# Two-layer trunk: convolution mixer, gated recurrence and two feed-forward blocks

A Trainium2 kernel in Tile, and a series of changes to it. Each change is traced through the code, then its result is given.

The kernel carries a 1024 by 1024 residual in eight DRAM tiles `hd[k]` and passes it through a convolution mixer, a feed-forward block, a gated recurrence and a second feed-forward block. In `gemm_steps` and `Up.product` TensorE multiplies values split into high and low `F32R` parts, three matmuls per step, into `[P, H]` PSUM tiles that take four banks under tag `g` and four under tag `m`. ScalarE and VectorE drain those banks into SBUF, which holds among others 72 `act` slots, three `tmp` slots, two `nacc` slots, and the weight tags `wraw`, `wh` and `wl`. Weights arrive by DMA from the sync queue, and some results go back to `hd` by accumulating DMAs from GpSimd. Tile supplies the semaphores, and slots of a tag pass on in the order in which the code first writes its tiles.

## The inputs

The reference program's inputs, by name, type and shape:

~~~text
x: float32 [1, 1024, 1024]
norm_mix_g: float32 [2, 1024]
norm_ffn_g: float32 [2, 1024]
final_g: float32 [1024]
cp_w_in: float32 [1, 1024, 1536]
cp_dw_w: float32 [1, 31, 512]
cp_dw_b: float32 [1, 512]
cp_ln_g: float32 [1, 512]
cp_ln_b: float32 [1, 512]
cp_pool_w: float32 [1, 4, 128, 128]
cp_pool_scale: float32 [1, 512]
cp_w_out: float32 [1, 1024, 1024]
hg_w_in: float32 [1, 1024, 4096]
hg_lb_logits: float32 [2, 1024]
hg_gn_g: float32 [1, 1024]
hg_w_out: float32 [1, 1024, 1024]
ffn_w1: float32 [2, 1024, 2816]
ffn_w3: float32 [2, 1024, 2816]
ffn_w2: float32 [2, 2816, 1024]
~~~

## The kernel

This version passes the check below. Parts that the changes do not touch are left out, as marked.

~~~python
from contextlib import ExitStack, nullcontext
import numpy as np
import concourse.bass as bass
import concourse.tile as tile
from concourse import mybir
from concourse._compat import with_exitstack
F32 = mybir.dt.float32
F32R = mybir.dt.float32r
I32 = mybir.dt.int32
U8 = mybir.dt.uint8
AF = mybir.ActivationFunctionType
ALU = mybir.AluOpType
AX = mybir.AxisListType
P = 128
T = 1024
D = 1024
KT = D // P
H = 512
NH = T // H
DCONV = 512
CW = 31
NC4 = DCONV // P
PAD = 32
HEADS = 8
EPS = 1e-6
PH = 4
PG = P // PH
PT = T // PH
PS = (CW - 2 + PH) // PH + 1
RSQRT_MAGIC = float(0x5F3759DF)
R_MIX, R_FFN, R_DWB, R_LNG, R_LNB, R_PSC, R_GN, R_LB, R_FIN, R_END = 0, 16, 32, 36, 40, 44, 48, 56, 72, 80
@with_exitstack
def trunk(ctx: ExitStack, tc: tile.TileContext, a, out):
    nc = tc.nc
    PSUM = bass.MemoryType.PSUM
    const = ctx.enter_context(tc.tile_pool(name="const", bufs=1))
    dram = ctx.enter_context(tc.tile_pool(name="dram", bufs=1, space=bass.MemoryType.DRAM))
    actp = ctx.enter_context(tc.tile_pool(name="actp", bufs=1))
    psg = ctx.enter_context(tc.tile_pool(name="psg", bufs=4, space=PSUM))
    psm = ctx.enter_context(tc.tile_pool(name="psm", bufs=4, space=PSUM))
    nacc = ctx.enter_context(tc.tile_pool(name="nacc", bufs=3))
    wpool = ctx.enter_context(tc.tile_pool(name="wpool", bufs=1))
    NACT, NRAW, NSPLIT = 72, 2, 3
    HI = 1_000_000
    def gbank(name):
        return psg.tile([P, H], F32, tag="g", name=name)
    def mbank(name):
        return psm.tile([P, H], F32, tag="m", name=name)
    def act(name):
        return actp.tile([P, H], F32R, tag="act", name=name, bufs=NACT)
    def f32(t):
        return t.bitcast(F32)
    ident = const.tile([P, P], F32, name="ident")
    prow = actp.tile([P, H], F32, tag="act", name="prow", bufs=NACT)[:R_END, :P]
    dwrow = actp.tile([P, H], F32, tag="act", name="dwrow", bufs=NACT)[:CW * NC4, :P]
    masks = const.tile([P, 9, 64], U8, name="masks")
# ... lines 57 to 60 left out
    ones_r = const.tile([P, P], F32R, name="ones")
    ones = f32(ones_r)
    nc.scalar.activation(ones_r, ident, AF.Identity, scale=0.0, bias=1.0)
    prm = const.tile([P, R_END], F32, name="prm")
    lb = const.tile([P, HEADS], F32, name="lb")
    oml = const.tile([P, HEADS], F32, name="oml")
    def setup_params():
        pt = mbank("pt_prm")
        nc.tensor.transpose(pt[:, :R_END], prow, ident[:R_END, :R_END])
        nc.vector.tensor_copy(prm, pt[:, :R_END])
    def setup_taps(dww):
        pw = mbank("pt_dww")
        nc.tensor.transpose(pw[:, :CW * NC4], dwrow, ident[:CW * NC4, :CW * NC4])
        nc.vector.tensor_copy(dww.rearrange("p j c -> p (j c)"), pw[:, :CW * NC4])
    def setup_lower_bounds():
        l0, l1 = prm[:, R_LB:R_LB + 8], prm[:, R_LB + 8:R_LB + 16]
        e = const.tile([P, 2, HEADS], F32, name="lb_e")
        m = const.tile([P, HEADS], F32, name="lb_m")
# ... lines 79 to 89 left out
    small = ctx.enter_context(tc.tile_pool(name="small", bufs=4))
    def rsqrt(v, n, name):
        y = small.tile([P, 8], F32, tag="rs_y", name=f"y_{name}")[:, :n]
        t = small.tile([P, 8], F32, tag="rs_t", name=f"t_{name}")[:, :n]
        nc.vector.tensor_scalar(y.bitcast(I32), v.bitcast(I32), -0.5, RSQRT_MAGIC, ALU.mult, ALU.add)
        for _ in range(3):
            nc.vector.scalar_tensor_tensor(t, y, -0.5, y, ALU.mult, ALU.mult)
            nc.vector.tensor_tensor(t, t, v, ALU.mult)
            nc.vector.scalar_tensor_tensor(y, t, 1.5, y, ALU.add, ALU.mult)
        return y
    def mean_rsqrt(ss, n, count, name):
        v = small.tile([P, 8], F32, tag="rs_v", name=f"v_{name}")[:, :n]
        nc.vector.tensor_scalar(v, ss, 1.0 / count, EPS, ALU.mult, ALU.add)
        return rsqrt(v, n, name)
    uid = [0]
    def sooner(n=400):
        return tc.high_priority(offset=n)
    def load(src, shape, leng=None):
        uid[0] += 1
        i, n = uid[0], shape[0] * shape[1]
        raw = wpool.tile([P, 1024], F32, tag="wraw", name=f"wr{i}", bufs=NRAW)[:, :n]
        wh = wpool.tile([P, 1024], F32R, tag="wh", name=f"wh{i}", bufs=NSPLIT)[:, :n]
        wl = wpool.tile([P, 1024], F32R, tag="wl", name=f"wl{i}", bufs=NSPLIT)[:, :n]
        nc.sync.dma_start(out=raw.rearrange("p (a b) -> p a b", a=shape[0]), in_=src)
        nc.scalar.copy(wh, raw)
        (leng or nc.vector).tensor_tensor(wl, raw, f32(wh), ALU.subtract)
        v = lambda t: t.rearrange("p (a b) -> p a b", a=shape[0])
        return v(wh), v(wl)
    def cols(w, m0, nm=1, k0=0, nk=None):
        nk = nk or w.shape[0] // P
        return w[k0 * P:(k0 + nk) * P, m0 * P:(m0 + nm) * P].rearrange("(a p) b -> p a b", p=P), (nk, nm * P)
    last_product = []
    def gemm_steps(ps, w, mo, xs):
        wh, wl = w
        for k, (xh, xl) in enumerate(xs):
            lh, ll = wh[:, k, mo * P:(mo + 1) * P], wl[:, k, mo * P:(mo + 1) * P]
            with tc.issue_after(last_product[0]) if k == 0 and last_product else nullcontext():
                nc.tensor.matmul(ps, lh, xh, start=k == 0, stop=False)
            nc.tensor.matmul(ps, lh, xl, start=False, stop=False)
            mm = nc.tensor.matmul(ps, ll, xh, start=False, stop=k == len(xs) - 1)
            yield
        last_product[:] = [mm.ins]
    def gemm(*args):
        for _ in gemm_steps(*args):
            pass
    def split(src, name, scale=None):
        hi, lo = act(f"{name}h"), act(f"{name}l")
        if scale is None:
            nc.scalar.copy(hi, src)
            nc.vector.tensor_tensor(lo, src, f32(hi), ALU.subtract)
        else:
            nc.scalar.activation(hi, src, AF.Copy, scale=scale)
            nc.vector.scalar_tensor_tensor(lo, src, scale, f32(hi), ALU.mult, ALU.subtract)
        return hi, lo
    hd = [dram.tile([P, T], F32, name=f"hd{k}") for k in range(KT)]
    def staged(name):
        return actp.tile([P, H], F32, tag="act", name=name, bufs=NACT)
    def temp(name):
        return nacc.tile([P, H], F32, tag="tmp", name=name)
    def broadcast(y, name, room, bank=mbank):
        yh = small.tile([P, 4], F32R, tag="bc_h", name=f"yh_{name}")
        yl = small.tile([P, 4], F32, tag="bc_l", name=f"yl_{name}")
        nc.vector.tensor_copy(yh, y)
        nc.vector.tensor_tensor(yl, y, f32(yh), ALU.subtract)
        bc = bank(f"bc_{name}")
        for i, v in enumerate((f32(yh), yl)):
            dg = room(f"dg{i}_{name}").bitcast(F32R)
            nc.vector.tensor_tensor(dg.rearrange("p (t q) -> p t q", q=P), ident.unsqueeze(1).to_broadcast([P, 4, P]),
                                    v.unsqueeze(2).to_broadcast([P, 4, P]), ALU.mult)
            nc.tensor.matmul(bc, ones_r, dg, start=i == 0, stop=i == 1)
        return bc
    class Norm:
        def __init__(self, name, grow, last=False):
            self.name, self.grow, self.last = name, grow, last
            self.acc = [None] * NH
            self.xs = [[None] * KT for _ in range(NH)]
        def squares(self, k, hf, h, t0=0, n=H):
            t = slice(t0, t0 + n)
            if k == 0:
                if t0 == 0:
                    self.acc[hf] = nacc.tile([P, H], F32, tag="nacc", name=f"nacc_{self.name}{hf}", bufs=2)
                nc.scalar.activation(self.acc[hf][:, t], h[:, t], AF.Square)
            else:
                sq = temp(f"sq_{self.name}{k}_{hf}_{t0}")[:, :n]
                nc.scalar.activation(sq, h[:, t], AF.Square)
                acc = self.acc[hf][:, t]
                (nc.vector if self.last else nc.gpsimd).tensor_tensor(acc, acc, sq, ALU.add)
        def gain(self, k):
            return prm[:, self.grow + k:self.grow + k + 1]
        def gather(self, k, hf, h, t0=0, n=H):
            self.squares(k, hf, h, t0, n)
            if self.last:
                self.xs[hf][k] = h
                nc.scalar.activation(h[:, t0:t0 + n], h[:, t0:t0 + n], AF.Copy, scale=self.gain(k))
            else:
                self.xs[hf][k] = split(h, f"hn_{self.name}{k}_{hf}", scale=self.gain(k))
        def rstd(self, hf, t0=0, n=H):
            nt = n // P
            ps = mbank(f"ss_{self.name}{hf}_{t0}")
            for t in range(nt):
                o = t0 + t * P
                nc.tensor.matmul(ps[:, t:t + 1], self.acc[hf][:, o:o + P], ones[:, 0:1], start=True, stop=True)
            return mean_rsqrt(ps[:, :nt], nt, D, f"{self.name}{hf}_{t0}")
        def rows(self, hf, y, bank=mbank):
            ps = broadcast(y, f"{self.name}{hf}", staged, bank)
            bc = nacc.tile([P, H], F32, tag="nacc", name=f"bcs_{self.name}{hf}", bufs=2)
            nc.scalar.copy(bc, ps)
            return bc
    class PairNorm(Norm):
        def __init__(self, name, grow):
            super().__init__(name, grow)
            self.h = [[None] * KT for _ in range(NH)]
            self.ops = {z: [None] * (KT // 2) for z in ("b11", "b21", "b22", "t1", "t2", "t3", "t4")}
        def gather(self, k, hf, h, t0=0, n=H):
# ... lines 204 to 227 left out
            ops["b22"][i] = split(h22, f"{nm}b22_{i}", scale=go)
    def half(hf):
        return slice(hf * H, (hf + 1) * H)
    def accumulate(k, hf, ps, name):
        o = temp(f"ev_{name}{k}_{hf}")
        nc.scalar.copy(o, ps)
        nc.gpsimd.dma_start(out=hd[k][:, half(hf)], in_=o, accum_op=ALU.add)
    def fetch(k, hf, name):
        h = staged(f"h_{name}{k}_{hf}")
        nc.sync.dma_start(out=h, in_=hd[k][:, half(hf)])
        return h
    class Ahead:
        def __init__(self, name, order):
            self.name, self.order, self.got = name, list(order), {}
        def __call__(self, k, hf):
            i = self.order.index((k, hf))
            for kk in self.order[:i + 3]:
                if kk not in self.got:
                    self.got[kk] = fetch(*kk, self.name)
            return self.got[k, hf]
    def add_residual(h, ps, t0=0, n=H):
        nc.vector.tensor_tensor(h[:, t0:t0 + n], h[:, t0:t0 + n], ps, ALU.add)
    def put_back(k, hf, h, eng=nc.scalar):
        eng.dma_start(out=hd[k][:, half(hf)], in_=h)
    def layer0_mixer(norm_next):
        with tc.tile_pool(name="m0", bufs=2, reuse_waits="tile") as pool:
            xs = [[None] * KT for _ in range(NH)]
            rs, ys = [None] * NH, [None] * NH
            def load_x(hf):
                xt = []
                for t in range(4):
                    xt.append([staged(f"x{hf}_{t}_{i}") for i in range(2)])
                    for i in range(2):
                        nc.sync.dma_start(out=xt[t][i], in_=a["x"][0, hf * H + t * P:hf * H + (t + 1) * P, i * H:(i + 1) * H])
                return xt
            def squares(hf, xt):
                v = small.tile([P, 8], F32, tag="x_ss", name=f"x_ss{hf}", bufs=2)
                for t in range(4):
                    for i in range(2):
                        nc.scalar.activation(temp(f"xq{hf}_{t}_{i}"), xt[t][i], AF.Square,
                                             accum_out=v[:, 4 * i + t:4 * i + t + 1])
                return v
            def row_norms(hf, v):
                nc.vector.tensor_tensor(v[:, :4], v[:, :4], v[:, 4:], ALU.add)
                ys[hf] = mean_rsqrt(v[:, :4], 4, D, f"x{hf}")
                ps = broadcast(ys[hf], f"x{hf}", temp)
                rs[hf] = nacc.tile([P, H], F32, tag="nacc", name=f"bcs_x{hf}", bufs=2)
                nc.scalar.copy(rs[hf], ps)
            def transpose_in(hf, xt, k, bank=mbank):
                ps = bank(f"xT{hf}_{k}")
                for t in range(4):
                    o = k % 4 * P
                    nc.tensor.transpose(ps[:, t * P:(t + 1) * P], xt[t][k // 4][:, o:o + P], ident)
                return ps
            def keep(hf, k, ps):
                xs[hf][k] = split(ps, f"hn0_{k}_{hf}", scale=prm[:, R_MIX + k:R_MIX + k + 1])
            def hold(hf, k, ps):
                h = held[k, hf] = staged(f"h0_{k}_{hf}")
                if k % 2:
                    nc.vector.tensor_copy(h, ps)
                else:
                    nc.scalar.copy(h, ps)
            ats, held = [None] * NC4, {}
            def glu_tile(c):
                if c < NC4 - 1:
                    at = pool.tile([P, PAD + T], F32, tag="a", name=f"a{c}", bufs=2)
                    nc.gpsimd.memset(at[:, :PAD], 0.0)
                else:
                    at = [staged(f"a{c}_{i}") for i in range(2)]
                ats[c] = at
                return at
            def glu(at, c, wv, wg, halves=range(NH)):
                pvs = []
                for hf in halves:
                    pv = gbank(f"av{c}_{hf}")
                    gemm(pv, wv, 0, xs[hf])
                    pvs.append(pv)
                for hf, pv in zip(halves, pvs):
                    pg = gbank(f"ag{c}_{hf}")
                    gemm(pg, wg, 0, xs[hf])
                    sg = temp(f"sg{c}_{hf}")
                    nc.vector.tensor_tensor(sg, pg, rs[hf], ALU.mult)
                    nc.scalar.activation(sg, sg, AF.Sigmoid)
                    if c < NC4 - 1:
                        o = at[:, PAD + hf * H:PAD + (hf + 1) * H]
                        nc.vector.tensor_tensor(o, pv, rs[hf], ALU.mult)
                        nc.vector.tensor_tensor(o, o, sg, ALU.mult)
                        continue
                    v = temp(f"av{c}_{hf}s")
                    nc.vector.tensor_tensor(v, pv, rs[hf], ALU.mult)
                    v, sg = (x.rearrange("p (t r) -> p t r", r=PH) for x in (v, sg))
                    for i in range(2):
                        o = at[i].rearrange("p (r t) -> p t r", r=2)[:, hf * PT // 2:(hf + 1) * PT // 2, :]
                        nc.vector.tensor_tensor(o, v[:, :, 2 * i:2 * i + 2], sg[:, :, 2 * i:2 * i + 2], ALU.mult)
            w_in = a["cp_w_in"][0]
            w_out = a["cp_w_out"][0]
            with tc.high_priority(offset=2 * HI):
                x0 = load_x(0)
                setup_params()
                dww = pool.tile([P, CW, NC4], F32, name="dww", bufs=1)
                setup_taps(dww)
                wv = load(*cols(w_in, 0), leng=nc.gpsimd)
                at = glu_tile(0)
                v0 = squares(0, x0)
                pend = [(0, k, transpose_in(0, x0, k, gbank if 3 < k < 7 else mbank)) for k in range(KT)]
                wg = load(*cols(w_in, 4), leng=nc.gpsimd)
                x1 = load_x(1)
                for p in pend[:7]:
                    keep(*p)
                hold(*pend[0])
                keep(*pend[7])
                for p in pend[1:]:
                    hold(*p)
                for k in range(KT):
                    ps = transpose_in(1, x1, k)
                    keep(1, k, ps)
                    hold(1, k, ps)
                row_norms(0, v0)
                glu(at, 0, wv, wg, [0])
                row_norms(1, squares(1, x1))
                glu(at, 0, wv, wg, [1])
            for kk, h in held.items():
                put_back(*kk, h, nc.sync)
            for i in range(0, 9, 5):
                m = min(5, 9 - i)
                mrow = staged(f"mrow{i}")[:, :m * 64]
                nc.sync.dma_start(out=mrow, in_=a["c_masks"][:, i * 64:(i + m) * 64])
                nc.gpsimd.tensor_copy(masks[:, i:i + m], mrow.rearrange("p (l t) -> p l t", t=64))
            band = pool.tile([P, 2, NC4, P], F32, name="band", bufs=1)
            nc.sync.dma_start(out=band, in_=a["c_band"].rearrange("p (b g t) -> p b g t", b=2, t=P))
            bprev = pool.tile([P, NC4, 16], F32, name="bprev", bufs=1)
            nc.sync.dma_start(out=bprev, in_=a["c_bprev"].rearrange("p (g t) -> p g t", t=16))
            ybuf = [[staged(f"y{c}_{hf}") for hf in range(NH)] for c in range(NC4)]
            for y in sum(ybuf[:NC4 - 1], []):
                nc.gpsimd.memset(y[:, :1], 0.0)
            def tap(at, j, t0, n):
                o = PAD - CW + 1 + j + t0
                return at[:, o:o + n]
            def conv(c, hf):
                acc, at, t0, n = ybuf[c][hf], ats[c], hf * H, H
                for j in range(CW):
                    if j == 0:
                        nc.vector.tensor_scalar(acc, tap(at, j, t0, n), dww[:, j, c:c + 1],
                                                prm[:, R_DWB + c:R_DWB + c + 1], ALU.mult, ALU.add)
                    else:
                        nc.vector.scalar_tensor_tensor(acc, tap(at, j, t0, n), dww[:, j, c:c + 1], acc,
                                                       ALU.mult, ALU.add)
            traw = pool.tile([P, PH * PS * PH], F32, name="traw", bufs=1)
            nc.sync.dma_start(out=traw, in_=a["conv_taps"])
            taps = [pool.tile([P, PH * PS * PH], F32, name=f"taps{z}", bufs=1) for z in "hl"]
            nc.scalar.copy(taps[0].bitcast(F32R), traw)
            nc.vector.tensor_tensor(taps[1], traw, taps[0], ALU.subtract)
            diag = pool.tile([P, PG], F32, name="diag", bufs=1)
# ... lines 381 to 397 left out
            def conv_blocks(i, n):
                uid[0] += 1
                w = []
                for t, z in zip(taps, "hl"):
                    m = wpool.tile([P, 1024], F32R, tag=f"w{z}", name=f"cw{z}{i}", bufs=NSPLIT)[:, :n * P]
                    nc.gpsimd.tensor_tensor(
                        m.rearrange("p (a b) -> p a b", b=PG), diag.unsqueeze(1).to_broadcast([P, n * PH, PG]),
                        t[:, i * PH:(i + n) * PH].unsqueeze(2).to_broadcast([P, n * PH, PG]), ALU.mult)
                    w.append(m.rearrange("p (a b) -> p a b", b=P))
                return w
            def conv_by_phase(c, xq):
                bp = [staged(f"cb{i}") for i in range(2)]
                for i in range(PH * PS):
# ... lines 411 to 422 left out
                    if q % 2 and k == PS - 1:
                        nc.scalar.copy(yp, ps)
                        for qq in (q - 1, q):
                            for r in range(PH):
                                nc.sync.dma_start(out=bp[r // 2][qq * PG:(qq + 1) * PG, r % 2 * PT:(r % 2 + 1) * PT],
                                                  in_=yp[r * PG:(r + 1) * PG, qq % 2 * PT:(qq % 2 + 1) * PT])
                    if i % 8 == 7:
                        yield
                for i in range(2):
                    for hf in range(NH):
                        yv = ybuf[c][hf].rearrange("p (t r) -> p r t", r=PH)
                        bv = bp[i].rearrange("p (r t) -> p r t", r=2)[:, :, hf * PT // 2:(hf + 1) * PT // 2]
                        nc.scalar.activation(yv[:, 2 * i:2 * i + 2, :], bv, AF.Identity,
                                             bias=prm[:, R_DWB + c:R_DWB + c + 1])
                yield
            def project_a(c):
                with tc.high_priority(offset=HI):
                    wv, wg = load(*cols(w_in, c)), load(*cols(w_in, 4 + c))
                    glu(glu_tile(c), c, wv, wg)
            for hf in range(NH):
                conv(0, hf)
            project_a(1)
            for hf in range(NH):
                conv(1, hf)
            project_a(NC4 - 1)
            with tc.high_priority(offset=HI):
                xq = by_phase(NC4 - 1)
                ps_ = [[None] * NC4 for _ in range(NH)]
                us, vs = {}, {}
                def project_u(g, hf):
                    if hf == 0:
                        wu = load(*cols(w_in, 8 + g))
                        wp = pool.tile([P, P], F32, tag="wp", name=f"wp{g}", bufs=2)
                        nc.sync.dma_start(out=wp, in_=a["cp_pool_w"][0, g])
                        us["w"] = wu, wp
                    wu, wp = us["w"]
# ... lines 459 to 463 left out
                def map_u(g, hf):
                    u, wp = us[g, hf]
                    ps = mbank(f"uw{g}_{hf}")
                    for t in range(4):
                        nc.tensor.matmul(ps[:, t * P:(t + 1) * P], u[:, t * P:(t + 1) * P], wp, start=True, stop=True)
                    v = staged(f"v{g}_{hf}")
                    for t in range(4):
                        nc.scalar.activation(v[:, t * P:(t + 1) * P], ps[:, t * P:(t + 1) * P], AF.Copy,
                                             scale=ys[hf][:, t:t + 1])
                    vs[g, hf] = v
# ... lines 474 to 505 left out
            for hf in range(NH):
# ... lines 507 to 510 left out
                with tc.high_priority(offset=HI + HI // 2):
                    mu = mbank(f"mu{hf}")
                    nc.vector.tensor_tensor(ysum, ysum, ybuf[2][hf], ALU.add)
                    nc.tensor.matmul(mu, ones, ysum, start=True, stop=True)
                    ss = mbank(f"lss{hf}")
                    sqs = []
                    for c in range(NC4):
                        nc.vector.scalar_tensor_tensor(ybuf[c][hf], mu, -1.0 / DCONV, ybuf[c][hf], ALU.mult, ALU.add)
                        sq = staged(f"lsq{hf}_{c}")
                        nc.scalar.activation(sq, ybuf[c][hf], AF.Square)
                        sqs.append(sq)
                        if c:
                            nc.vector.tensor_tensor(sqs[0], sqs[0], sq, ALU.add)
                    for t in range(4):
                        nc.tensor.matmul(ss[:, t:t + 1], sqs[0][:, t * P:(t + 1) * P], ones[:, 0:1], start=True, stop=True)
                    y = mean_rsqrt(ss[:, :4], 4, DCONV, f"ln{hf}")
                    bc = broadcast(y, f"ln{hf}", staged)
                    for c in range(NC4):
                        t = staged(f"ly{hf}_{c}")
                        nc.vector.tensor_tensor(t, ybuf[c][hf], bc, ALU.mult)
                        nc.scalar.activation(t, t, AF.Silu, scale=prm[:, R_LNG + c:R_LNG + c + 1],
                                             bias=prm[:, R_LNB + c:R_LNB + c + 1])
                        as_[hf][c] = split(t, f"a{c}_{hf}")
            ahead = Ahead("oa", [(k, hf) for hf in range(NH) for k in range(KT)])
            for hf in range(NH):
                for m2 in range(4):
                    with sooner():
                        wo = load(*cols(w_out, 2 * m2, 2, 0, 4))
                    for mo in range(2):
                        h = ahead(2 * m2 + mo, hf)
                        po = gbank(f"oa{m2}_{mo}_{hf}")
                        gemm(po, wo, mo, as_[hf])
                        add_residual(h, po)
                        norm_next.gather(2 * m2 + mo, hf, h)
                        put_back(2 * m2 + mo, hf, h)
            setup_lower_bounds()
    BLOCKS = [2, 4, 4, 4, 4, 4]
    LAST_STEPS = (2, 4, 6)
    LAST_SPANS = [[(0, 0, H)], [(1, 0, H // 2)], [(1, H // 2, H // 2)]]
    def ffn(pool, layer, norm, norm_next, done=None):
        w1, w3, w2 = a["ffn_w1"][layer], a["ffn_w3"][layer], a["ffn_w2"][layer]
        nm = f"f{layer}"
        rs = [None] * NH
        hid = {}
        def wide(name):
            return pool.tile([P, T], F32, tag="su", name=name, bufs=3)
        class Up:
            def __init__(self, j, first=False, raw=None):
                self.j, self.nm, self.first = j, f"{nm}_{j}", first
                self.w, self.raw = {}, {}
                self.fetch("w1", w1, raw(f"{self.nm}w1") if raw else self.tile("wraw", "w1", NRAW))
                self.parts(self.cast(self.run(self.raw["w1"]), "a1"), 1, 2)
            def tile(self, tag, z, n):
                return wpool.tile([P, 1024], F32 if tag == "wraw" else F32R, tag=tag, name=f"{self.nm}{z}", bufs=n)
            def fetch(self, z, w, r):
                nc.sync.dma_start(out=r.rearrange("p (k b) -> p k b", b=P),
                                  in_=w[:, self.j * P:(self.j + 1) * P].rearrange("(k p) b -> p k b", p=P))
                self.raw[z] = r
            def run(self, r):
                return r.rearrange("p (k b) -> p k b", b=P)
            def cast(self, src, z, n=1024):
                h, l = (self.tile(f"w{x}", z + x, NSPLIT)[:, :n] for x in "hl")
                hv, lv = self.run(h), self.run(l)
                nc.scalar.copy(hv, src)
                nc.vector.tensor_tensor(lv, src, f32(hv), ALU.subtract)
                return hv, lv
            def parts(self, c, *products):
                for at, i in enumerate(products):
                    self.w[i] = tuple(t.rearrange("p (i two) b -> p two i b", two=2)[:, at] for t in c)
            def sums(self):
                self.fetch("w3", w3, self.tile("wraw", "w3", NRAW))
                x = pool.tile([P, 1024], F32, tag="s23", name=f"{self.nm}s23", bufs=1)
                xv = x.rearrange("p (two i b) -> p two i b", two=2, b=P)
                a1, a2 = (self.raw[z].rearrange("p (i two b) -> p two i b", two=2, b=P) for z in ("w1", "w3"))
                nc.gpsimd.tensor_tensor(xv[:, 1], a1[:, 0], a2[:, 0], ALU.subtract)
                nc.vector.tensor_tensor(a2[:, 0], a2[:, 0], a2[:, 1], ALU.add)
                nc.vector.tensor_tensor(xv[:, 0], a2[:, 0], a1[:, 0], ALU.subtract)
                c = self.cast(self.run(x), "s23")
                self.w[6], self.w[7] = (tuple(t[:, i:i + 4] for t in c) for i in (0, 4))
                self.parts(self.cast(self.run(self.raw["w3"]), "a2"), 5, 4)
                nc.vector.tensor_tensor(a1[:, 1], a1[:, 1], xv[:, 0], ALU.subtract)
                self.w[3] = self.cast(a1[:, 1], "s4", 512)
            def product(self, i):
                xs = norm.ops[("b11", "b21", "b22", "t4", "t1", "t2", "t3")[i - 1]]
                wh, wl = self.w[i]
                ps = (gbank if i % 2 else mbank)(f"{self.nm}p{i}")
                for k, (xh, xl) in enumerate(xs):
                    with tc.issue_after(last_product[0]) if k == 0 and last_product else nullcontext():
                        nc.tensor.matmul(ps, wh[:, k], xh, start=k == 0, stop=False)
                    nc.tensor.matmul(ps, wh[:, k], xl, start=False, stop=False)
                    mm = nc.tensor.matmul(ps, wl[:, k], xh, start=False, stop=k == len(xs) - 1)
                last_product[:] = [mm.ins]
                return ps
            def p1(self):
                self.r1 = (staged if self.first else temp)(f"{self.nm}p1")
                nc.scalar.copy(self.r1, self.product(1))
            def p2(self):
                if not self.first:
                    self.s = wide(f"{self.nm}s")
                self.c11 = staged(f"{self.nm}c11") if self.first else self.s[:, half(0)]
                nc.vector.tensor_tensor(self.c11, self.r1, self.product(2), ALU.add)
            def gate(self, hf, c):
                s, u = (x[:, half(hf)] for x in (self.s, self.u))
                nc.vector.tensor_tensor(s, c, rs[hf], ALU.mult)
                nc.scalar.activation(s, s, AF.Silu)
                nc.vector.tensor_tensor(u, u, rs[hf], ALU.mult)
                nc.vector.tensor_tensor(s, s, u, ALU.mult)
                hid.setdefault(self.j, []).append(split(s, f"{nm}g{self.j}_{hf}"))
            def rest(self, scales=lambda: None):
                if self.first:
                    self.s = wide(f"{self.nm}s")
                self.u = wide(f"{self.nm}u")
                u2, u3 = temp(f"{self.nm}u2"), temp(f"{self.nm}u3")
                l, r = half(0), half(1)
                nc.vector.tensor_tensor(u2, self.r1, self.product(6), ALU.add)
                nc.vector.tensor_tensor(u3, u2, self.product(7), ALU.add)
                nc.vector.tensor_tensor(self.u[:, l], u3, self.product(4), ALU.add)
                if not self.first:
                    self.gate(0, self.c11)
                p5 = self.product(5)
                nc.vector.tensor_tensor(u2, u2, p5, ALU.add)
                nc.vector.tensor_tensor(self.u[:, r], u3, p5, ALU.add)
                nc.vector.tensor_tensor(self.s[:, r], u2, self.product(3), ALU.add)
                scales()
                if self.first:
                    self.gate(0, self.c11)
                self.gate(1, self.s[:, r])
        def norms(hf):
            rs[hf] = norm.rows(hf, norm.rstd(hf), gbank)
        def scales():
            for hf in range(NH):
                norms(hf)
        with sooner():
            first = Up(0, True), Up(1, True, wide)
        for x in first:
            with sooner():
                x.p1()
        with sooner():
            first[0].sums()
        for x in first:
            x.p2()
        first[0].rest(scales)
        first[1].sums()
        first[1].rest()
        j0 = 0
        pending = iter(())
        for b, nb in enumerate(BLOCKS):
            for j in range(j0, j0 + nb) if b else ():
                x = Up(j)
                x.sums()
                x.p1()
                x.p2()
                x.rest()
            xs = [[hid[j][hf] for j in range(j0, j0 + nb)] for hf in range(NH)]
            last = b == len(BLOCKS) - 1
            per = 8 // nb
            spans = [[(0, 0, H)], [(1, 0, H)]] if done is None else LAST_SPANS
            ahead = Ahead(nm, [(k, hf) for hf in range(NH) for k in range(KT)])
            def product(mg, mo, hf, w, t0=0, n=H):
                po = gbank(f"{nm}o{b}_{mg}_{mo}_{hf}_{t0}")[:, :n]
                gemm(po, w, mo, [tuple(x[:, t0:t0 + n] for x in xhl) for xhl in xs[hf]])
                return po
            def down(mg, hf, w, t0=0, n=H):
                for mo in range(per):
                    k = mg + mo
                    h = ahead(k, hf)
                    add_residual(h, product(mg, mo, hf, w, t0, n), t0, n)
                    if k in LAST_STEPS:
                        next(pending, None)
                    norm_next.gather(k, hf, h, t0, n)
                    if done is None:
                        put_back(k, hf, h)
            if not last:
                for mg in range(0, KT, per):
                    w = load(*cols(w2, mg, per, j0, nb))
                    os = [wide(f"{nm}ev{b}_{mg + i}") for i in range(per)]
                    for hf in range(NH):
                        for i in range(per):
                            nc.scalar.copy(os[i][:, half(hf)], product(mg, i, hf, w))
                    for i in range(per):
                        nc.gpsimd.dma_start(out=hd[mg + i], in_=os[i], accum_op=ALU.add)
            else:
                for span in spans:
                    for mg in range(0, KT, per):
                        with sooner():
                            w = load(*cols(w2, mg, per, j0, nb))
                        for sp in span:
                            down(mg, sp[0], w, *sp[1:])
                    if done is not None:
                        for _ in pending:
                            pass
                        pending = done(*span[0])
            for _ in pending:
                pass
            j0 += nb
    def hgrn(pool, norm, norm_next):
        w_in, w_out = a["hg_w_in"][0], a["hg_w_out"][0]
        xs = norm.xs
        rs, ys = [None] * NH, [None] * NH
        state = [None] * HEADS
        def tl(tag, name, bufs):
            if tag in "QKGV":
                return staged(name)
            return pool.tile([P, H], F32, tag=tag, name=name, bufs=bufs)
        BEFORE = {0: 7, 2: 4, 4: 5, 6: 3, "k": 2, "S": 2, "o": 1, "T": 10}
        OUT_AT = {3: (([0, 1], (0, 1)),), 7: (([2, 3], (0, 1)), ([4, 5], (0,)))}
        V = [[None] * NH for _ in range(HEADS)]
# ... lines 718 to 741 left out
        def project(hd, tiles):
            F, Q, K, G = tiles
# ... lines 744 to 746 left out
            def forget(hf):
                if hd == 0:
                    rs[hf] = norm.rows(hf, ys[hf])
                f = tl("F", f"F{hd}_{hf}", 2)
                nc.vector.tensor_tensor(f, pf[hf], rs[hf], ALU.mult)
                nc.scalar.activation(f, f, AF.Sigmoid)
                nc.vector.tensor_scalar(f, f, oml[:, hd:hd + 1], lb[:, hd:hd + 1], ALU.mult, ALU.add)
                k = tl("K", f"K{hd}_{hf}", 2)
                nc.vector.tensor_scalar(k, f, -1.0, 1.0, ALU.mult, ALU.add)
                F[hf], K[hf] = f, k
# ... lines 757 to 785 left out
        def recur(hd, hf, late, F, Q, K, G):
# ... lines 787 to 791 left out
            S = tl("S", f"S{nm}", 1)
# ... lines 793 to 796 left out
            for lv in range(0, 6, 2):
# ... lines 798 to 801 left out
                M = pool.tile([P, 3, H // 2], F32, tag="M", name=f"M{nm}_{lv}", bufs=1)
                m1 = M[:, 1].rearrange("p (b two n) -> p b two n", two=2, n=n)
                def mult(o, x, i):
                    nc.vector.tensor_tensor(o, x, t4[:, :, i:i + 1].to_broadcast([P, nb, x.shape[2]]), ALU.mult)
# ... lines 806 to 822 left out
                u2 = small.tile([P, 2 * nb], F32, tag=f"tot{lv}", name=f"tot{nm}_{lv}", bufs=1)
                nc.vector.tensor_tensor(u2, t2[:, :, 0], t2[:, :, 1], ALU.mult)
                u2 = u2.rearrange("p (b two) -> p b two", two=2)
                nt = small.tile([P, nb], F32, tag=f"tot{lv + 1}", name=f"tot{nm}_{lv + 1}", bufs=1)
# ... lines 827 to 848 left out
            nt = small.tile([P, 4], F32, tag="tot6", name=f"tot{nm}_6", bufs=2)
# ... lines 850 to 881 left out
            ss = small.tile([P, 4], F32, tag="oss", name=f"oss{nm}", bufs=2)
            nc.vector.tensor_reduce(ss, sq.rearrange("p (c q) -> p c q", q=P), AX.X, ALU.add)
            y = mean_rsqrt(ss, 4, P, f"o{nm}")
            on = temp(f"on{nm}")
            nc.vector.tensor_tensor(on.rearrange("p (c q) -> p c q", q=P), po.rearrange("p (c q) -> p c q", q=P),
                                    y.unsqueeze(2).to_broadcast([P, 4, P]), ALU.mult)
            def gate():
                pT = mbank(f"poT{nm}")
                for c in range(4):
                    nc.tensor.transpose(pT[:, ch[c]], on[:, ch[c]], ident)
                og = temp(f"og{nm}")
                nc.vector.scalar_tensor_tensor(og, pT, prm[:, R_GN + hd:R_GN + hd + 1], G, ALU.mult, ALU.mult)
                ogs[hf][hd] = split(og, f"og{nm}")
            late.append(gate)
        ogs = [[None] * HEADS for _ in range(NH)]
        def project_out(hds, halves, ahead=None):
            n = len(hds)
            per = 8 // n
            for mg in range(0, KT, per):
                with sooner() if ahead else nullcontext():
                    w = load(*cols(w_out, mg, per, hds[0], n))
                for mo in range(per):
                    for hf in halves:
                        h = ahead and ahead(mg + mo, hf)
                        po = gbank(f"ho{hds[0]}_{mg}_{mo}_{hf}")
                        yield from gemm_steps(po, w, mo, [ogs[hf][x] for x in hds])
                        if ahead:
                            add_residual(h, po)
                            norm_next.gather(mg + mo, hf, h)
                            put_back(mg + mo, hf, h)
                        else:
                            accumulate(mg + mo, hf, po, f"ho{hds[0]}_")
        def new_tiles():
            return [[None] * NH for _ in range(4)]
        def filler(hd, tiles):
            if hd + 1 < HEADS:
                yield from project(hd + 1, tiles)
            for hds, halves in OUT_AT.get(hd, ()):
                yield from project_out(hds, halves)
# ... lines 921 to 927 left out
            def advance(n):
                for _ in range(n):
                    next(fill, None)
                    for d in list(due):
                        d[0] -= 1
                        if d[0] <= 0:
                            due.remove(d)
                            d[1]()
# ... lines 936 to 946 left out
        for hds, hf in (([6, 7], 0), ([4, 5, 6, 7], 1)):
            for _ in project_out(hds, [hf], ahead):
                pass
    def finish(norm, hf, t0, n):
        y = norm.rstd(hf, t0, n)
        for i in range(n // P):
# ... lines 953 to 968 left out
    with tc.tile_pool(name="f0", bufs=1, reuse_waits="tile") as pool:
        ffn(pool, 0, n_f0, n_m1)
    with tc.tile_pool(name="m1", bufs=3, reuse_waits="tile") as pool:
        hgrn(pool, n_m1, n_f1)
    with tc.tile_pool(name="f1", bufs=1, reuse_waits="tile") as pool:
        ffn(pool, 1, n_f1, n_out, lambda *span: finish(n_out, *span))
def _level_masks():
    s, i = np.arange(P)[:, None], np.arange(64)
    m = np.zeros((P, 9, 64), np.float32)
    for lv in range(3):
        n = 4 ** lv
        t = (i // n) * 2 * n + n + i % n
        m[:, 3 * lv] = (s // (2 * n) == t // (2 * n)) & (s % (2 * n) < n)
        t = (i // (2 * n)) * 4 * n + 2 * n + i % (2 * n)
        same = s // (4 * n) == t // (4 * n)
        m[:, 3 * lv + 1] = same & (s % (4 * n) // n == 1)
        m[:, 3 * lv + 2] = same & (s % (4 * n) // n == 0)
    return m.reshape(P, 9 * 64)
def _bands():
    s, t = np.arange(P)[:, None], np.arange(P)[None, :]
    own, prev = np.zeros((P, 2, NC4, P)), np.zeros((P, NC4, 16))
    for g in range(NC4):
        w = 2 << g
        inside = (s <= t) & (s > t - w)
        own[:, 0, g] = inside / np.minimum(t + 1, w) - (s == t)
        own[:, 1, g] = inside / w - (s == t)
        prev[:, g] = (s - P > t - w)[:, :16] / w
    return own.reshape(P, -1).astype(np.float32), prev.reshape(P, -1).astype(np.float32)
def _conv_taps(w):
    m = np.zeros((PH, PG, PH, PS, PH), w.dtype)
    for r in range(PH):
        for k in range(PS):
            for o in range(PH):
                lag = PH * k + o - r
                if 0 <= lag < CW:
                    m[r, :, :, k, o] = w[CW - 1 - lag].reshape(PH, PG).T
    return m.reshape(P, PH * PS * PH)
_INS = ["x", "cp_w_in", "cp_dw_w", "cp_pool_w", "cp_w_out", "hg_w_in", "hg_w_out", "ffn_w1", "ffn_w3", "ffn_w2"]
_PARAMS = ["norm_mix_g", "norm_ffn_g", "cp_dw_b", "cp_ln_g", "cp_ln_b", "cp_pool_scale", "hg_gn_g", "hg_lb_logits",
           "final_g"]
def kernel(**inputs):
# ... lines 1010 to 1019 left out
    for n, v in arrays.items():
        feed[f"in_{n}"] = v
        aps[n] = nc.dram_tensor(f"in_{n}", v.shape, mybir.dt.from_np(v.dtype), kind="ExternalInput").ap()
    out = nc.dram_tensor("out_0", (1, T, D), F32, kind="ExternalOutput").ap()
# ... lines 1024 to 1028 left out
~~~

## The check

Each version is built for the chip and then run in the instruction-level simulator with its race detector on. The run must end, and the outputs must be finite and agree with the reference within bounds. A version can fail by a data race (a PSUM bank conflict among them), a semaphore race, a deadlock, NaN or inf, wrong values, a read of memory that it has not written, or a refusal by the build. The simulator fills memory that was never written with NaN and refuses most reads of bytes that still belong to an earlier tile. Tile gives a tile its slot at its first write; tiles of one tag take their slots in the order in which the code first writes them, while other ready work may be reordered; a deadlock over slots is found when the kernel is built.

## Change 1, to the kernel above

~~~diff
--- before.py
+++ after.py
@@ -102,8 +102,6 @@
         nc.vector.tensor_scalar(v, ss, 1.0 / count, EPS, ALU.mult, ALU.add)
         return rsqrt(v, n, name)
     uid = [0]
-    def sooner(n=400):
-        return tc.high_priority(offset=n)
     def load(src, shape, leng=None):
         uid[0] += 1
         i, n = uid[0], shape[0] * shape[1]
@@ -146,12 +144,12 @@
         return actp.tile([P, H], F32, tag="act", name=name, bufs=NACT)
     def temp(name):
         return nacc.tile([P, H], F32, tag="tmp", name=name)
-    def broadcast(y, name, room, bank=mbank):
+    def broadcast(y, name, room):
         yh = small.tile([P, 4], F32R, tag="bc_h", name=f"yh_{name}")
         yl = small.tile([P, 4], F32, tag="bc_l", name=f"yl_{name}")
         nc.vector.tensor_copy(yh, y)
         nc.vector.tensor_tensor(yl, y, f32(yh), ALU.subtract)
-        bc = bank(f"bc_{name}")
+        bc = mbank(f"bc_{name}")
         for i, v in enumerate((f32(yh), yl)):
             dg = room(f"dg{i}_{name}").bitcast(F32R)
             nc.vector.tensor_tensor(dg.rearrange("p (t q) -> p t q", q=P), ident.unsqueeze(1).to_broadcast([P, 4, P]),
@@ -190,8 +188,8 @@
                 o = t0 + t * P
                 nc.tensor.matmul(ps[:, t:t + 1], self.acc[hf][:, o:o + P], ones[:, 0:1], start=True, stop=True)
             return mean_rsqrt(ps[:, :nt], nt, D, f"{self.name}{hf}_{t0}")
-        def rows(self, hf, y, bank=mbank):
-            ps = broadcast(y, f"{self.name}{hf}", staged, bank)
+        def rows(self, hf, y):
+            ps = broadcast(y, f"{self.name}{hf}", staged)
             bc = nacc.tile([P, H], F32, tag="nacc", name=f"bcs_{self.name}{hf}", bufs=2)
             nc.scalar.copy(bc, ps)
             return bc
@@ -358,8 +356,6 @@
             bprev = pool.tile([P, NC4, 16], F32, name="bprev", bufs=1)
             nc.sync.dma_start(out=bprev, in_=a["c_bprev"].rearrange("p (g t) -> p g t", t=16))
             ybuf = [[staged(f"y{c}_{hf}") for hf in range(NH)] for c in range(NC4)]
-            for y in sum(ybuf[:NC4 - 1], []):
-                nc.gpsimd.memset(y[:, :1], 0.0)
             def tap(at, j, t0, n):
                 o = PAD - CW + 1 + j + t0
                 return at[:, o:o + n]
@@ -439,6 +435,8 @@
                 with tc.high_priority(offset=HI):
                     wv, wg = load(*cols(w_in, c)), load(*cols(w_in, 4 + c))
                     glu(glu_tile(c), c, wv, wg)
+            for y in ybuf[NC4 - 2]:
+                nc.gpsimd.memset(y[:, :1], 0.0)
             for hf in range(NH):
                 conv(0, hf)
             project_a(1)
@@ -534,8 +532,7 @@
             ahead = Ahead("oa", [(k, hf) for hf in range(NH) for k in range(KT)])
             for hf in range(NH):
                 for m2 in range(4):
-                    with sooner():
-                        wo = load(*cols(w_out, 2 * m2, 2, 0, 4))
+                    wo = load(*cols(w_out, 2 * m2, 2, 0, 4))
                     for mo in range(2):
                         h = ahead(2 * m2 + mo, hf)
                         po = gbank(f"oa{m2}_{mo}_{hf}")
@@ -636,17 +633,14 @@
                     self.gate(0, self.c11)
                 self.gate(1, self.s[:, r])
         def norms(hf):
-            rs[hf] = norm.rows(hf, norm.rstd(hf), gbank)
+            rs[hf] = norm.rows(hf, norm.rstd(hf))
         def scales():
             for hf in range(NH):
                 norms(hf)
-        with sooner():
-            first = Up(0, True), Up(1, True, wide)
+        first = Up(0, True), Up(1, True, wide)
         for x in first:
-            with sooner():
-                x.p1()
-        with sooner():
-            first[0].sums()
+            x.p1()
+        first[0].sums()
         for x in first:
             x.p2()
         first[0].rest(scales)
@@ -692,8 +686,7 @@
             else:
                 for span in spans:
                     for mg in range(0, KT, per):
-                        with sooner():
-                            w = load(*cols(w2, mg, per, j0, nb))
+                        w = load(*cols(w2, mg, per, j0, nb))
                         for sp in span:
                             down(mg, sp[0], w, *sp[1:])
                     if done is not None:
@@ -898,8 +891,7 @@
             n = len(hds)
             per = 8 // n
             for mg in range(0, KT, per):
-                with sooner() if ahead else nullcontext():
-                    w = load(*cols(w_out, mg, per, hds[0], n))
+                w = load(*cols(w_out, mg, per, hds[0], n))
                 for mo in range(per):
                     for hf in halves:
                         h = ahead and ahead(mg + mo, hf)
~~~

The change removes `sooner` and the `bank` argument, so `broadcast` always takes a bank from `mbank`, and it limits the early `memset` to `ybuf[NC4 - 2]`, placed just before the convolutions. Two things are to be checked: whether every `act` tile first written after `ybuf[0]` and `ybuf[1]` can wait for `conv` to write them, and whether the four `m` banks serve `rstd`, `broadcast` and `product` together.

Tiles of tag `act` get their slots in code order: `ybuf[2]` by the `memset`, `ybuf[0]` by `conv(0, hf)`, `ybuf[1]` by `conv(1, hf)`, then the `staged` halves of `glu_tile(3)`. The first tap of `conv(0, hf)` reads `ats[0]`, `dww` and `prm`, all written above it. `conv(1, hf)` reads `ats[1]` from `project_a(1)`, which reads the `hn0` pairs and otherwise takes `wraw`, `wh`, `wl`, `g`, `tmp` and the second of two `a` slots. It takes no `act` tile, so nothing that either convolution needs stands behind its own `ybuf`, and later tiles merely wait for that first tap.

In `first[0].rest(scales)` the `m` tiles follow as products 6 and 4, then `ss` and `bc` for each half. A product is read by its add, `ss` by the `tensor_scalar` of `mean_rsqrt`, `bc` by `nc.scalar.copy(bc, ps)`. That copy needs an `nacc` slot, which `rstd(hf)` frees as it finishes with `self.acc[hf]`. No reader needs a later `m` bank, so four rotate. Every printed `with sooner()` goes with its definition, and priority alone ordered only ready work.

Verdict: it passes the check.

Result: the version passed the check.

## Change 2, on top of change 1

~~~diff
--- before.py
+++ after.py
@@ -330,11 +330,9 @@
                 pend = [(0, k, transpose_in(0, x0, k, gbank if 3 < k < 7 else mbank)) for k in range(KT)]
                 wg = load(*cols(w_in, 4), leng=nc.gpsimd)
                 x1 = load_x(1)
-                for p in pend[:7]:
+                for p in pend:
                     keep(*p)
-                hold(*pend[0])
-                keep(*pend[7])
-                for p in pend[1:]:
+                for p in pend:
                     hold(*p)
                 for k in range(KT):
                     ps = transpose_in(1, x1, k)
~~~

The change runs `keep` on all eight entries of `pend` first and only then `hold` on all eight. Two things are to be checked: whether the `m` bank for `xT0_7` can come free although `keep(*pend[7])` first writes its `act` tiles ahead of `hold(*pend[0])`, and whether the `act` slots suffice for the `hn0` pairs, the `h0` tiles and `x1` in this order.

`transpose_in` puts entries 0 to 3 of `pend` in `mbank`, 4 to 6 in `gbank`, and entry 7 in `mbank` again. Tag `m` has four banks, so `xT0_7` is the fifth of these tiles and needs one of the first four released. Each of those has two readers, its `keep` and its `hold`. `keep` writes two `act` tiles and `hold` writes one, `h0_k_0`, also `act`. In the new order the pair of `keep(*pend[7])` is first written before `h0_0_0`.

That closes a circle. `xT0_7` waits for a bank; all four are held until `hold` of entries 0, 1, 2 or 3. Each of those holds must give an `act` tile its slot after `hn0_7_0h` and `hn0_7_0l`. The pair's first write, `nc.scalar.activation(hi, src, AF.Copy, scale=scale)`, reads `xT0_7`.

The number of `act` slots is not at fault: `prow`, `dwrow`, 16 `x` tiles, 16 `hn0` tiles and 8 `h0` tiles make 42 of 72. The order of the tag alone blocks, and the build deadlocks.

Verdict: it deadlocks.

Result: the version deadlocked.

~~~text
DeadlockException: Deadlock detected!
Tile a2_1183 (needed by I-1184, InstMemset from kernel.py::292) is waiting for a slot of tag 'a' of pool 'm0' (bufs=2); all of that tag's slots are held by a0_130, a1_650.
Tile xT0_7_184 (needed by I-185, InstMatmult from kernel.py::278) is waiting for a slot of tag 'm' of pool 'psm' (bufs=4); all of that tag's slots are held by xT0_0_149, xT0_1_154, xT0_2_159, xT0_3_164.
Tile wp2_1333 (needed by I-1334, InstDMACopy from kernel.py::452) is waiting for a slot of tag 'wp' of pool 'm0' (bufs=2); all of that tag's slots are held by wp0_998, wp1_1070.
Tile wh4_645 (needed by I-648, InstTensorCopy from kernel.py::112) is waiting for a slot of tag 'wh' of pool 'wpool' (bufs=3); all of that tag's slots are held by wh1_125, wh2_190, wh3_639.
[cut]
~~~

## Change 3, on top of change 1

~~~diff
--- before.py
+++ after.py
@@ -622,15 +622,12 @@
                 nc.vector.tensor_tensor(u2, self.r1, self.product(6), ALU.add)
                 nc.vector.tensor_tensor(u3, u2, self.product(7), ALU.add)
                 nc.vector.tensor_tensor(self.u[:, l], u3, self.product(4), ALU.add)
-                if not self.first:
-                    self.gate(0, self.c11)
+                scales()
+                self.gate(0, self.c11)
                 p5 = self.product(5)
                 nc.vector.tensor_tensor(u2, u2, p5, ALU.add)
                 nc.vector.tensor_tensor(self.u[:, r], u3, p5, ALU.add)
                 nc.vector.tensor_tensor(self.s[:, r], u2, self.product(3), ALU.add)
-                scales()
-                if self.first:
-                    self.gate(0, self.c11)
                 self.gate(1, self.s[:, r])
         def norms(hf):
             rs[hf] = norm.rows(hf, norm.rstd(hf))
@@ -677,12 +674,13 @@
             if not last:
                 for mg in range(0, KT, per):
                     w = load(*cols(w2, mg, per, j0, nb))
-                    os = [wide(f"{nm}ev{b}_{mg + i}") for i in range(per)]
-                    for hf in range(NH):
-                        for i in range(per):
-                            nc.scalar.copy(os[i][:, half(hf)], product(mg, i, hf, w))
-                    for i in range(per):
-                        nc.gpsimd.dma_start(out=hd[mg + i], in_=os[i], accum_op=ALU.add)
+                    for m2 in range(0, per, 2):
+                        os = [wide(f"{nm}ev{b}_{mg + m2 + i}") for i in range(2)]
+                        for hf in range(NH):
+                            for i in range(2):
+                                nc.scalar.copy(os[i][:, half(hf)], product(mg, m2 + i, hf, w))
+                        for i in range(2):
+                            nc.gpsimd.dma_start(out=hd[mg + m2 + i], in_=os[i], accum_op=ALU.add)
             else:
                 for span in spans:
                     for mg in range(0, KT, per):
~~~

The change calls `scales()` and `gate(0, self.c11)` before product 5 in every `rest`, and evacuates the non-final `w2` products in pairs of `wide` tiles. Two things are to be checked: whether `rs[0]` and both operands of `gate(0, self.c11)` are written by then for every `Up`, and whether the three `su` slots serve `s`, `u`, the raw tile of `first[1]` and the pairs.

`first[0].rest(scales)` is the first `rest` called, and its `scales()` binds `rs[0]` and `rs[1]` just above the gate. `first[1].rest()` and every later `Up` pass the empty default and read the same filled list. The gate's operand `self.c11` comes from `p2`, called before `rest`, and `self.u[:, l]` from the add just above `scales()`. For the first two `self.s` is made at the top of `rest`; for the others `c11` is its left half. `hid` still receives half 0 before half 1.

The three `su` slots first go to the raw tile of `first[1]` and to `u` and `s` of `first[0]`. The latter two end with `gate(1, ...)`; the raw tile ends with the last `cast` in `first[1].sums()`, which takes no `su` tile. So `u` and `s` of `first[1]` wait only on earlier code. A later `Up` uses two slots. A pair of evacuation tiles uses two, and its copies and DMAs precede the next pair. `mg + m2 + i` covers 0 to 7 once for `per` 4 and `per` 2.

Verdict: it passes the check.

Result: the version passed the check.

## Change 4, on top of change 3

~~~diff
--- before.py
+++ after.py
@@ -144,14 +144,14 @@
         return actp.tile([P, H], F32, tag="act", name=name, bufs=NACT)
     def temp(name):
         return nacc.tile([P, H], F32, tag="tmp", name=name)
-    def broadcast(y, name, room):
+    def broadcast(y, name, bank=mbank):
         yh = small.tile([P, 4], F32R, tag="bc_h", name=f"yh_{name}")
         yl = small.tile([P, 4], F32, tag="bc_l", name=f"yl_{name}")
         nc.vector.tensor_copy(yh, y)
         nc.vector.tensor_tensor(yl, y, f32(yh), ALU.subtract)
-        bc = mbank(f"bc_{name}")
+        bc = bank(f"bc_{name}")
         for i, v in enumerate((f32(yh), yl)):
-            dg = room(f"dg{i}_{name}").bitcast(F32R)
+            dg = temp(f"dg{i}_{name}").bitcast(F32R)
             nc.vector.tensor_tensor(dg.rearrange("p (t q) -> p t q", q=P), ident.unsqueeze(1).to_broadcast([P, 4, P]),
                                     v.unsqueeze(2).to_broadcast([P, 4, P]), ALU.mult)
             nc.tensor.matmul(bc, ones_r, dg, start=i == 0, stop=i == 1)
@@ -189,7 +189,7 @@
                 nc.tensor.matmul(ps[:, t:t + 1], self.acc[hf][:, o:o + P], ones[:, 0:1], start=True, stop=True)
             return mean_rsqrt(ps[:, :nt], nt, D, f"{self.name}{hf}_{t0}")
         def rows(self, hf, y):
-            ps = broadcast(y, f"{self.name}{hf}", staged)
+            ps = broadcast(y, f"{self.name}{hf}")
             bc = nacc.tile([P, H], F32, tag="nacc", name=f"bcs_{self.name}{hf}", bufs=2)
             nc.scalar.copy(bc, ps)
             return bc
@@ -245,8 +245,8 @@
             return self.got[k, hf]
     def add_residual(h, ps, t0=0, n=H):
         nc.vector.tensor_tensor(h[:, t0:t0 + n], h[:, t0:t0 + n], ps, ALU.add)
-    def put_back(k, hf, h, eng=nc.scalar):
-        eng.dma_start(out=hd[k][:, half(hf)], in_=h)
+    def put_back(k, hf, h):
+        nc.scalar.dma_start(out=hd[k][:, half(hf)], in_=h)
     def layer0_mixer(norm_next):
         with tc.tile_pool(name="m0", bufs=2, reuse_waits="tile") as pool:
             xs = [[None] * KT for _ in range(NH)]
@@ -268,7 +268,7 @@
             def row_norms(hf, v):
                 nc.vector.tensor_tensor(v[:, :4], v[:, :4], v[:, 4:], ALU.add)
                 ys[hf] = mean_rsqrt(v[:, :4], 4, D, f"x{hf}")
-                ps = broadcast(ys[hf], f"x{hf}", temp)
+                ps = broadcast(ys[hf], f"x{hf}")
                 rs[hf] = nacc.tile([P, H], F32, tag="nacc", name=f"bcs_x{hf}", bufs=2)
                 nc.scalar.copy(rs[hf], ps)
             def transpose_in(hf, xt, k, bank=mbank):
@@ -280,12 +280,13 @@
             def keep(hf, k, ps):
                 xs[hf][k] = split(ps, f"hn0_{k}_{hf}", scale=prm[:, R_MIX + k:R_MIX + k + 1])
             def hold(hf, k, ps):
-                h = held[k, hf] = staged(f"h0_{k}_{hf}")
+                h = temp(f"h0_{k}_{hf}")
                 if k % 2:
                     nc.vector.tensor_copy(h, ps)
                 else:
                     nc.scalar.copy(h, ps)
-            ats, held = [None] * NC4, {}
+                put_back(k, hf, h)
+            ats = [None] * NC4
             def glu_tile(c):
                 if c < NC4 - 1:
                     at = pool.tile([P, PAD + T], F32, tag="a", name=f"a{c}", bufs=2)
@@ -328,13 +329,11 @@
                 at = glu_tile(0)
                 v0 = squares(0, x0)
                 pend = [(0, k, transpose_in(0, x0, k, gbank if 3 < k < 7 else mbank)) for k in range(KT)]
+                for p in pend:
+                    keep(*p)
                 wg = load(*cols(w_in, 4), leng=nc.gpsimd)
                 x1 = load_x(1)
-                for p in pend[:7]:
-                    keep(*p)
-                hold(*pend[0])
-                keep(*pend[7])
-                for p in pend[1:]:
+                for p in pend:
                     hold(*p)
                 for k in range(KT):
                     ps = transpose_in(1, x1, k)
@@ -344,8 +343,6 @@
                 glu(at, 0, wv, wg, [0])
                 row_norms(1, squares(1, x1))
                 glu(at, 0, wv, wg, [1])
-            for kk, h in held.items():
-                put_back(*kk, h, nc.sync)
             for i in range(0, 9, 5):
                 m = min(5, 9 - i)
                 mrow = staged(f"mrow{i}")[:, :m * 64]
@@ -522,9 +519,9 @@
                     for t in range(4):
                         nc.tensor.matmul(ss[:, t:t + 1], sqs[0][:, t * P:(t + 1) * P], ones[:, 0:1], start=True, stop=True)
                     y = mean_rsqrt(ss[:, :4], 4, DCONV, f"ln{hf}")
-                    bc = broadcast(y, f"ln{hf}", staged)
+                    bc = broadcast(y, f"ln{hf}")
                     for c in range(NC4):
-                        t = staged(f"ly{hf}_{c}")
+                        t = temp(f"ly{hf}_{c}")
                         nc.vector.tensor_tensor(t, ybuf[c][hf], bc, ALU.mult)
                         nc.scalar.activation(t, t, AF.Silu, scale=prm[:, R_LNG + c:R_LNG + c + 1],
                                              bias=prm[:, R_LNB + c:R_LNB + c + 1])
~~~

The change moves the `dg`, `ly` and `h0` tiles to `temp`, lets `hold` store to `hd` at once, and runs `keep` on all of `pend` before `hold`. Two things are to be checked: whether `hold(*pend[0])` can release its `m` bank before `keep(*pend[7])` needs `xT0_7`, and whether the three `tmp` slots suffice when `scales()` runs `broadcast` while `u2` and `u3` live.

`xT0_7` is the fifth `m` tile of `pend` on four banks, and the bank of `xT0_0` comes free after `keep(*pend[0])` and `hold(*pend[0])`. `hold` now writes a `tmp` tile. Ahead of it in that tag stand only the eight `xq0` tiles, each touched by one activation that reads `x0`. The `act` pair of `keep(*pend[7])` is in another tag, so the hold can run first, release the bank and let the transpose proceed. Later `h0` tiles pass through three slots, each released by its `put_back` DMA. These stores precede the fetches of `Ahead("oa", ...)` in code, and Tile orders the accesses to `hd`.

`scales()` does work only in `first[0].rest`, where `r1` is `staged`. The live `tmp` tiles are then `u2` and `u3`, which leaves one slot. Each `dg` is written by one vector multiply and read by one matmul into `bc`, which needs no further `tmp` tile. `dg0` and `dg1` of both halves pass through that slot in turn. An `ly` tile likewise ends with its `split`, which writes `act`.

Verdict: it passes the check.

Result: the version passed the check.

## Change 5, on top of change 3

~~~diff
--- before.py
+++ after.py
@@ -144,14 +144,14 @@
         return actp.tile([P, H], F32, tag="act", name=name, bufs=NACT)
     def temp(name):
         return nacc.tile([P, H], F32, tag="tmp", name=name)
-    def broadcast(y, name, room):
+    def broadcast(y, name, bank=mbank):
         yh = small.tile([P, 4], F32R, tag="bc_h", name=f"yh_{name}")
         yl = small.tile([P, 4], F32, tag="bc_l", name=f"yl_{name}")
         nc.vector.tensor_copy(yh, y)
         nc.vector.tensor_tensor(yl, y, f32(yh), ALU.subtract)
-        bc = mbank(f"bc_{name}")
+        bc = bank(f"bc_{name}")
         for i, v in enumerate((f32(yh), yl)):
-            dg = room(f"dg{i}_{name}").bitcast(F32R)
+            dg = temp(f"dg{i}_{name}").bitcast(F32R)
             nc.vector.tensor_tensor(dg.rearrange("p (t q) -> p t q", q=P), ident.unsqueeze(1).to_broadcast([P, 4, P]),
                                     v.unsqueeze(2).to_broadcast([P, 4, P]), ALU.mult)
             nc.tensor.matmul(bc, ones_r, dg, start=i == 0, stop=i == 1)
@@ -189,7 +189,7 @@
                 nc.tensor.matmul(ps[:, t:t + 1], self.acc[hf][:, o:o + P], ones[:, 0:1], start=True, stop=True)
             return mean_rsqrt(ps[:, :nt], nt, D, f"{self.name}{hf}_{t0}")
         def rows(self, hf, y):
-            ps = broadcast(y, f"{self.name}{hf}", staged)
+            ps = broadcast(y, f"{self.name}{hf}")
             bc = nacc.tile([P, H], F32, tag="nacc", name=f"bcs_{self.name}{hf}", bufs=2)
             nc.scalar.copy(bc, ps)
             return bc
@@ -245,8 +245,8 @@
             return self.got[k, hf]
     def add_residual(h, ps, t0=0, n=H):
         nc.vector.tensor_tensor(h[:, t0:t0 + n], h[:, t0:t0 + n], ps, ALU.add)
-    def put_back(k, hf, h, eng=nc.scalar):
-        eng.dma_start(out=hd[k][:, half(hf)], in_=h)
+    def put_back(k, hf, h):
+        nc.scalar.dma_start(out=hd[k][:, half(hf)], in_=h)
     def layer0_mixer(norm_next):
         with tc.tile_pool(name="m0", bufs=2, reuse_waits="tile") as pool:
             xs = [[None] * KT for _ in range(NH)]
@@ -268,7 +268,7 @@
             def row_norms(hf, v):
                 nc.vector.tensor_tensor(v[:, :4], v[:, :4], v[:, 4:], ALU.add)
                 ys[hf] = mean_rsqrt(v[:, :4], 4, D, f"x{hf}")
-                ps = broadcast(ys[hf], f"x{hf}", temp)
+                ps = broadcast(ys[hf], f"x{hf}")
                 rs[hf] = nacc.tile([P, H], F32, tag="nacc", name=f"bcs_x{hf}", bufs=2)
                 nc.scalar.copy(rs[hf], ps)
             def transpose_in(hf, xt, k, bank=mbank):
@@ -328,13 +328,11 @@
                 at = glu_tile(0)
                 v0 = squares(0, x0)
                 pend = [(0, k, transpose_in(0, x0, k, gbank if 3 < k < 7 else mbank)) for k in range(KT)]
+                for p in pend:
+                    keep(*p)
                 wg = load(*cols(w_in, 4), leng=nc.gpsimd)
                 x1 = load_x(1)
-                for p in pend[:7]:
-                    keep(*p)
-                hold(*pend[0])
-                keep(*pend[7])
-                for p in pend[1:]:
+                for p in pend:
                     hold(*p)
                 for k in range(KT):
                     ps = transpose_in(1, x1, k)
@@ -344,8 +342,6 @@
                 glu(at, 0, wv, wg, [0])
                 row_norms(1, squares(1, x1))
                 glu(at, 0, wv, wg, [1])
-            for kk, h in held.items():
-                put_back(*kk, h, nc.sync)
             for i in range(0, 9, 5):
                 m = min(5, 9 - i)
                 mrow = staged(f"mrow{i}")[:, :m * 64]
@@ -522,9 +518,9 @@
                     for t in range(4):
                         nc.tensor.matmul(ss[:, t:t + 1], sqs[0][:, t * P:(t + 1) * P], ones[:, 0:1], start=True, stop=True)
                     y = mean_rsqrt(ss[:, :4], 4, DCONV, f"ln{hf}")
-                    bc = broadcast(y, f"ln{hf}", staged)
+                    bc = broadcast(y, f"ln{hf}")
                     for c in range(NC4):
-                        t = staged(f"ly{hf}_{c}")
+                        t = temp(f"ly{hf}_{c}")
                         nc.vector.tensor_tensor(t, ybuf[c][hf], bc, ALU.mult)
                         nc.scalar.activation(t, t, AF.Silu, scale=prm[:, R_LNG + c:R_LNG + c + 1],
                                              bias=prm[:, R_LNB + c:R_LNB + c + 1])
~~~

The change moves the `dg` and `ly` tiles to `temp`, runs `keep` on all of `pend` before `hold`, and deletes the loop that stored `held` through `put_back`. Two things are to be checked: whether each `hd[k]` half is written before `Ahead("oa", ...)` fetches it, and whether `xT0_7` can get an `m` bank while `keep(*pend[7])` precedes `hold(*pend[0])` in the `act` order.

`hold` copies a transposed tile into `h0_k_hf` and enters it in `held`. The deleted loop was its only reader, and the only store to `hd` ahead of `Ahead("oa", ...)` in the printed mixer; the `put_back` there follows the fetch of the same half. The fetched residual would thus lack the tiles in `held`, which nothing stores to `hd`. That is a fault of the run, and the build comes before it.

Entries 0 to 3 of `pend` fill the four `m` banks, and `xT0_7` is the fifth `m` tile of `pend`. A bank is released after both `keep` and `hold` of its entry. `hold` here still writes a `staged` tile, so `h0_0_0` has tag `act` and is first written after `hn0_7_0h`, `hn0_7_0l` and the eight `x1` tiles.

`hn0_7_0h` is first written by an activation that reads `xT0_7`. `xT0_7` waits for a bank, the bank for a hold of entries 0 to 3, that hold for its `act` turn behind `hn0_7_0h`, and `hn0_7_0h` for `xT0_7`. The circle is found while the kernel is built, so the missing store is never reached.

Verdict: it deadlocks.

Result: the version deadlocked.

~~~text
DeadlockException: Deadlock detected!
Tile a2_1167 (needed by I-1168, InstMemset from kernel.py::292) is waiting for a slot of tag 'a' of pool 'm0' (bufs=2); all of that tag's slots are held by a0_130, a1_634.
Tile xT0_7_184 (needed by I-185, InstMatmult from kernel.py::278) is waiting for a slot of tag 'm' of pool 'psm' (bufs=4); all of that tag's slots are held by xT0_0_149, xT0_1_154, xT0_2_159, xT0_3_164.
Tile wp2_1317 (needed by I-1318, InstDMACopy from kernel.py::450) is waiting for a slot of tag 'wp' of pool 'm0' (bufs=2); all of that tag's slots are held by wp0_982, wp1_1054.
Tile wr6_814 (needed by I-817, InstDMACopy from kernel.py::111) is waiting for a slot of tag 'wraw' of pool 'wpool' (bufs=2); all of that tag's slots are held by wr4_628, wr5_808.
[cut]
~~~
